# A change to a kernel

A Trainium2 kernel in raw Bass. Each change is traced through the code before it is run; then its result is given, and at the end why.

## The inputs

From the reference program:

~~~python
D_MODEL = 2048
BATCH = 1
SEQ = 256
DEPTH = 2
HEAD_DIM = 64
N_MIX_HEADS = D_MODEL // HEAD_DIM
A_HEADS = N_MIX_HEADS // 4
A_KV_HEADS = A_HEADS // 4
B_HEADS = N_MIX_HEADS // 4
C_HEADS = N_MIX_HEADS - A_HEADS - B_HEADS
C_KV_HEADS = C_HEADS // 4
A_W = A_HEADS * HEAD_DIM
A_KV_W = A_KV_HEADS * HEAD_DIM
B_W = B_HEADS * HEAD_DIM
C_W = C_HEADS * HEAD_DIM
C_KV_W = C_KV_HEADS * HEAD_DIM
MIX_WIDTH = A_W + B_W + C_W
IN_SIZES = [A_W, A_KV_W, A_KV_W, B_W, B_W, B_W, C_W, C_KV_W, C_KV_W]
IN_WIDTH = sum(IN_SIZES)
IN_SPLITS = [int(v) for v in np.cumsum(IN_SIZES)[:-1]]
WINDOW = 128
A_BLOCK = 128
T5_BUCKETS = 32
T5_MAX_DIST = 128
GRID_W = 64
NA_ROWS_MAX = 8
NA_COLS = 16
NA_QCOLS = 16
C_BLOCK = 128
ROPE_THETA = 10000.0
D_FF = 4 * D_MODEL
EPS = 1e-6
MASK_VALUE = -1e30
EXPAND = 2
D_INNER = EXPAND * D_MODEL
CONV_K = 4
LRU_WIDTH = D_INNER // 2
LRU_BLOCKS = 16
LRU_BLOCK = LRU_WIDTH // LRU_BLOCKS
LRU_C = 8.0
MLSTM_WIDTH = D_INNER - LRU_WIDTH
SSD_GROUPS = 8
def setup_inputs(seed=0):
    out = dict(first_inputs(seed))
    for name, value in second_inputs(seed + 1).items():
        if name != "x":
            out[name + "_2"] = value
    return out
def setup_inputs(seed=0):
    import zlib
    import numpy as np
    out = dict(_drawn_inputs(seed))
    spreads = {}
    factors = {'a_sink': 8.0,
     'c_q_gain': 4.127,
     'c_k_gain': 3.989,
     'out_gain_a': 4.043,
     'out_gain_b': 3.976,
     'e_lru_ba_2': 30.56,
     'e_lru_bx_2': 8.0,
     'e_conv_m_b_2': 5.682,
     'e_m_norm_2': 5.722,
     'o_conv_b_2': 3.556,
     'out_gain_c': 3.868,
     'e_conv_l_b_2': 3.041}
    for name, (base, spread) in spreads.items():
        noise = np.random.default_rng([zlib.crc32(name.encode()), seed]).standard_normal(out[name].shape)
        drawn = base * np.exp(spread * noise) if base else spread * noise
        out[name] = __import__('jax').numpy.asarray(drawn.astype(out[name].dtype))
    for name, factor in factors.items():
        out[name] = (out[name] * factor).astype(out[name].dtype)
    return out
~~~

## The kernel

This version passes the check below. Parts that the changes do not touch are left out, as marked.

~~~python
from contextlib import ExitStack
import numpy as np
import concourse.bass as bass
from concourse import mybir
F32 = mybir.dt.float32
F32R = mybir.dt.float32r
ACT = mybir.ActivationFunctionType
ALU = mybir.AluOpType
AX = mybir.AxisListType
P = 128
S = 256
D = 2048
KT = D // P
DEPTH = 2
DFF = 4 * D
DH = 64
# ... lines 17 to 20 left out
GC = 256
TK = KT // 2
SLOTS = 4
A_H, A_KV, B_H, C_H, C_KV = 8, 2, 8, 16, 4
# ... lines 25 to 29 left out
M_V = 512
# ... lines 31 to 33 left out
class Tally:
    def __init__(self):
        self.at = {}
    def __getitem__(self, name):
        return self.at.get(name, 0)
    def done(self, **counts):
        for name, n in counts.items():
            self.at[name] = self[name] + n
class Own:
    def __init__(self, eng, sem):
        self.eng, self.sem, self.n, self.ahead = eng, sem, 0, 0
# ... lines 45 to 47 left out
    def wait(self):
        self.eng.wait_ge(self.sem, self.n + self.ahead)
# ... lines 50 to 65 left out
        own.ahead = 0
        own.n = n0 + steps * (end - start)
def wait(eng, sem, value):
    if isinstance(value, int) and value <= 0:
        return
    eng.wait_ge(sem, value)
def stages():
    out = [dict(kind="load"), dict(kind="bias_a")]
    for l in range(DEPTH):
        out.append(dict(kind="bias_b", l=l))
        out.append(dict(kind="norm", gain=("norm_mix", l)))
        out.append(dict(kind="gemm", w=("w_in", l), k0=0, c0=0, ng=15, act=0, evac="store", dst="qkv"))
        out.append(dict(kind="rope", l=l))
        out.append(dict(kind="attend", l=l))
        out.append(dict(kind="mix", l=l))
        out.append(dict(kind="gemm", w=("w_o", l), k0=0, c0=0, ng=8, act=1, evac="resid"))
        out.append(dict(kind="norm", gain=("norm_mlp", l)))
# ... lines 83 to 85 left out
    out.append(dict(kind="norm_x", gain=("norm_final", None)))
    e_in, e_out = ("e_w_in_2", 0), ("e_w_out_2", 0)
    out.append(dict(kind="norm", gain=("e_norm_2", 0)))
    out.append(dict(kind="gemm", w=e_in, k0=0, c0=0, ng=8, act=0, evac="store", dst="wide_a"))
    out.append(dict(kind="lru"))
    out.append(dict(kind="gemm", w=e_in, k0=0, c0=2 * D, ng=8, act=0, evac="gate"))
    out.append(dict(kind="gemm", w=e_out, k0=0, c0=0, ng=8, act=1, evac="resid"))
    out.append(dict(kind="gemm", w=e_in, k0=0, c0=D, ng=8, act=0, evac="store", dst="wide_a"))
    out.append(dict(kind="gemm", w=e_in, k0=0, c0=3 * D, ng=8, act=0, evac="silu", dst="wide_b"))
    out.append(dict(kind="mconv"))
    out.append(dict(kind="mproj", parts=["qk", "v"], ng=4))
    out.append(dict(kind="mgates"))
    out.append(dict(kind="mproj", parts=["o"], ng=2))
    out.append(dict(kind="mlstm"))
    out.append(dict(kind="gemm", w=e_out, k0=D, c0=0, ng=8, act=1, evac="resid"))
    o_in, o_out = ("o_w_in_2", 0), ("o_w_out_2", 0)
    out.append(dict(kind="norm", gain=("o_norm_2", 0)))
    out.append(dict(kind="gemm", w=o_in, k0=0, c0=2 * N_DI, ng=8, act=0, evac="store", dst="wide_a"))
    out.append(dict(kind="gemm", w=o_in, k0=0, c0=2 * N_DI + D + N_SSD_H - GC, ng=1, act=0, evac="store", dst="tail"))
    out.append(dict(kind="ssd_pre"))
    for g in range(N_G):
        out.append(dict(kind="gemm", w=o_in, k0=0, c0=N_DI + 512 * g, ng=2, act=0, evac="store", dst="wide_b"))
        out.append(dict(kind="gemm", w=o_in, k0=0, c0=512 * g, ng=2, act=0, evac="silu", dst="wide_z"))
        out.append(dict(kind="ssd", g=g))
        if g % 4 == 3:
            out.append(dict(kind="gemm", w=o_out, k0=D * (g // 4), c0=0, ng=8, act=1, evac="resid"))
    out.append(dict(kind="norm_end", gain=("final_norm_2", None)))
    return out
def number(out):
    g = 0
    gemms = [s for s in out if s["kind"] in ("gemm", "mproj")]
# ... lines 117 to 124 stand in the diff
    for l in range(DEPTH):
        out += [(("norm_mix", l), 16), (("norm_mlp", l), 16), (("out_gain_a", l), 4), (("out_gain_b", l), 4),
                (("out_gain_c", l), 8), (("c_q_gain", l), 1), (("c_k_gain", l), 1)]
# ... lines 128 to 133 left out
def shape_constants():
# ... lines 135 to 140 left out
    swap = np.zeros((P, P), np.float32)
    swap[partner, f] = 1.0
# ... lines 143 to 164 left out
def build(nc, A, out, pick=None):
    plan = number(stages() if not pick else pick(stages()))
    first_gemm = next(s for s in plan if s["kind"] == "gemm")
    scr_a = nc.dram_tensor("scr_a", (A_H, P, 512), F32, kind="Internal").ap()
    scr_b = [nc.dram_tensor(f"scr_b{l}", (B_H * 7, 64, 128), F32, kind="Internal").ap() for l in range(DEPTH)]
    with ExitStack() as ctx:
        sems = {}
        def sem(name):
            if name not in sems:
                sems[name] = ctx.enter_context(nc.semaphore(name))
            return sems[name]
        def sb(name, shape, dt=F32, c=None):
# ... lines 177 to 184 left out
        eps = sb("eps", [P, 1])
        ones = sb("ones", [P, P])
        ident = sb("ident", [P, P])
        headsum = sb("headsum", [P, P])
        swap = sb("swap", [P, P])
        cos = sb("cos", [P, S])
# ... lines 191 to 196 left out
        vectors, n_rows = {}, 0
        for key, shape in vector_rows():
            vectors[key] = (n_rows, shape)
            n_rows += shape
        n_row_tiles = (n_rows + P - 1) // P
        columns = sb("columns", [P, n_rows])
        def column(key, k=0, n=1):
# ... lines 204 to 226 left out
        staged = sb("staged", [P, 2, 3, S])
        sq = sb("sq", [P, 2, 2, S])
        mx = sb("mx", [P, 2, 2, 2, 4])
# ... lines 230 to 238 stand in the diff
                 "tail": staged[:, 0, 0:2, :]}
        block = ctx.enter_context(nc.Block())
        def counts(s):
# ... lines 242 to 277 left out
            if k == "ssd":
                return dict(conved=2, sig=2, s_x=2, s_xt=2, s_cb=1, s_xdt=2, s_cbm=1, s_a=8, s_e=8, s_w=8, s_m=8, s_y=8,
                            s_g=1, s_sq=1, s_ss=1, s_std=1, u_ready=1, u_hi=1, act_ready=1)
            if k == "rope":
                return dict(r_sq=10, r_sum=10, r_std=10, r_n=10, r_rot=10, r_out=10)
            if k == "attend":
                return dict(v_turned=16, scored=32, p_turned=32, pv=16, v_in=16, s_in=16, expd=32,
# ... lines 285 to 291 stand in the diff
                body((s["ng"] - 1) // 2, (s["ng"] - 1) % 2)
                return
# ... lines 294 to 300 stand in the diff
            if s["ng"] % 2:
                body(n, 0)
        flat = {n: t[:, :, :].rearrange("p a b -> p (a b)") for n, t in (("std", std), ("rstd", rstd), ("big", big))}
        stdf, rstdf, bigf = flat["std"], flat["rstd"], flat["big"]
        squares = staged[:, :, :, :].rearrange("p a b c -> p (a b c)")[:, 0:4 * S]
# ... lines 306 to 323 left out
        def conv(own, dve, to, src, w, b, ft, tiles, last=None):
# ... lines 325 to 346 left out
        def _(sp):
            T = Tally()
            def weight_group(s, p, c):
                G = s["G0"] + c
                if s["kind"] == "mproj":
                    for j in range(2):
                        slot = 2 * (G % 2) + j
                        sp.wait_ge(sem("lo_ready"), 2 * (G + 2 * p) + j - SLOTS + 1)
                        part, h = mproj_tiles(s)[2 * (2 * p + c) + j]
                        w = A[f"e_w_{part}_2"][0]
                        for a in range(2):
                            src = w[h + a] if part in "qk" else w[h][:, a * GC:a * GC + GC]
# ... lines 359 to 362 left out
                w = A[s["w"][0]]
                w = w[s["w"][1]]
                for j in range(2):
                    slot = 2 * (G % 2) + j
                    wait(sp, sem("lo_ready"), 2 * (G + 2 * p) + j - SLOTS + 1)
# ... lines 368 to 373 stand in the diff
            for c in range(2):
                weight_group(first_gemm, 0, c)
            for s in plan:
                if s["kind"] in ("gemm", "mproj"):
                    n = s["ng"] // 2
                    if s["kind"] == "gemm":
# ... lines 380 to 389 left out
                if s["kind"] == "attend":
                    sp.wait_ge(sem("evacuated"), T["evacuated"])
                    sp.wait_ge(sem("rpb_out"), 16 * (s["l"] + 1))
                    for i in range(16):
# ... lines 394 to 400 left out
                        if i == 8:
                            sp.wait_ge(sem("r_out"), T["r_out"])
                        wait(sp, sem("scored"), T["scored"] + 2 * (i - 1))
                        st = staged[:, i % 2]
                        sg = sem(f"staged{i % 2}")
                        sp.dma_start(st[:, 0, :], qkv[:, q, :]).then_inc(sg, 16)
                        for e in range(2):
                            sp.dma_start(st[DH * e:DH * e + DH, 1, :],
                                         qkv[DH * kh[e]:DH * kh[e] + DH, k, :]).then_inc(sg, 16)
                            sp.dma_start(st[DH * e:DH * e + DH, 2, :],
                                         qkv[DH * vh[e]:DH * vh[e] + DH, v, :]).then_inc(sg, 16)
                if s["kind"] == "lru":
                    for n in range(KT):
                        if n == 0:
                            sp.wait_ge(sem("scored"), T["scored"])
                            sp.wait_ge(sem("v_turned"), T["v_turned"])
                        wait(sp, sem("gates"), n - 1)
                        for j, name in enumerate(("e_lru_wa_2", "e_lru_wx_2")):
                            sp.dma_start(staged[:, n % 2, j, 0:P], A[name][0, n]).then_inc(sem(f"lru_w{n % 2}"), 16)
                if s["kind"] == "mgates":
                    sp.wait_ge(sem("gates"), T["gates"])
                    sp.dma_start(wif.rearrange("p (k n) -> p k n", n=8),
                                 A["e_w_if_2"][0].rearrange("(k p) n -> p k n", p=P)).then_inc(sem("wif_in"), 16)
                if s["kind"] == "norm_end":
                    for i in range(8):
                        sp.wait_ge(sem("turned_out"), T["turned_out"] + i + 1)
# ... lines 427 to 429 left out
                    sp.wait_ge(sem("out_stored"), 16 * 8)
                T.done(**counts(s))
        @block.gpsimd
        def _(pool):
            T = Tally()
            for s in plan:
# ... lines 436 to 461 stand in the diff
                    pool.dma_start(small[0:8, 0:1], A["e_b_if_2"].rearrange("a b -> b a")
                                   ).then_inc(sem("const_dma"), 16)
                    pool.dma_start(small[DH:P, 1:2], A["o_dt_bias_2"].rearrange("a b -> b a")
                                   ).then_inc(sem("const_dma"), 16)
                    pool.dma_start(small[DH:P, 2:3], A["o_a_log_2"].rearrange("a b -> b a")
                                   ).then_inc(sem("const_dma"), 16)
                    pool.dma_start(skip[0:32, 0:2], A["o_d_skip_2"][0].rearrange("(a b) -> a b", b=2)
                                   ).then_inc(sem("const_dma"), 16)
                    pool.dma_start(prob[0:32, 0, 0, 0, 0:A_H], A["t5_table"]).then_inc(sem("t5_in"), 16)
                    pool.dma_start(probT[0:32, :, :, :].rearrange("p a b c -> p (a b c)")[:, 0:512],
                                   A["c_bucket"]).then_inc(sem("t5_in"), 16)
                    pool.dma_start(prob[0:A_H, 1, 0, :, :].rearrange("p a b -> p (a b)"),
                                   A["c_window"]).then_inc(sem("t5_in"), 16)
                if s["kind"] == "bias_a":
# ... lines 476 to 479 left out
                    for qt in range(2):
                        src = bass.AP(tensor=scr_a.tensor, offset=255 - P * qt, ap=[[511, P], [512 * P, A_H], [1, S]])
                        pool.dma_start(bias_a[:, :, qt, :], src).then_inc(sem("bias_a_in"), 16)
                if s["kind"] == "bias_b":
# ... lines 484 to 493 left out
                    for qt in range(2):
                        for rl in range(2):
                            for h in range(B_H):
                                src = bass.AP(tensor=scr_b[l].tensor, offset=(h * 7 + 3 - 2 * qt - rl) * 64 * P + 63,
                                              ap=[[127, 64], [64 * P, 4], [1, 64]])
                                pool.dma_start(bias_b[64 * rl:64 * rl + 64, h, qt, :].rearrange(
                                    "p (r c) -> p r c", c=64), src).then_inc(sem("bias_b_in"), 16)
                    pool.wait_ge(sem("bias_b_in"), 16 * 32 * (l + 1))
                    pool.wait_ge(sem("const_dma"), 16 * N_CONST)
# ... lines 503 to 515 left out
        def _(act):
            T = Tally()
            own = Own(act, sem("act_step"))
            def high_parts(G, p, halves=None):
                for j in range(2):
                    slot = 2 * (G % 2) + j
                    act.wait_ge(sem(f"raw{slot}"), 16 * (G // 2 + 1 + p))
                    if halves is not None:
# ... lines 524 to 533 stand in the diff
                if k in ("norm", "mix", "norm_x", "norm_end"):
                    wait(act, sem("evacuated"), T["evacuated"])
                    act.wait_ge(sem("x_in"), T["x_in"])
                    wait(act, sem("normed"), T["normed"])
                    if k == "mix":
                        act.wait_ge(sem("o_in"), T["o_in"])
                    src = o_raw if k == "mix" else x
# ... lines 541 to 544 left out
                    act.wait_ge(sem("const"), 2)
                    for j, n in enumerate((512, 512, 1024) if k == "mix" else (D,)):
                        act.wait_ge(sem("summed"), T["summed"] + ((2, 4, 8)[j] if k == "mix" else 8))
# ... lines 548 to 554 left out
                    elif k != "norm_x":
                        dst = act1 if k == "mix" else act0
# ... lines 557 to 561 left out
                if k == "gemm":
                    def group(p, c):
# ... lines 564 to 566 left out
                        if s["evac"] in ("gate", "silu"):
                            act.wait_ge(sem("evacuated"), s["G0"] + c + 2 * p + 1)
# ... lines 569 to 576 left out
                if k == "rope":
                    act.wait_ge(sem("evacuated"), T["evacuated"])
                    for n in range(10):
# ... lines 580 to 583 left out
                        act.activation(std[:, n % 2, :], ps[:, 4 + n % 2, 0:S], ACT.Sqrt, bias=eps[:, :],
                                       scale=1.0 / DH).then_inc(sem("r_std"), 1)
                if k == "attend":
# ... lines 587 to 596 left out
                    def exps(i, par, kind):
# ... lines 598 to 603 left out
                        if kind == "c":
                            for e in range(2):
                                act.wait_ge(sem("scored"), T["scored"] + 2 * i + e + 1)
                                wait(act, sem("p_turned"), T["p_turned"] + 2 * (i - 2) + e + 1)
                                act.activation(prob[:, par, e].rearrange("p a b -> p (a b)"), ps[:, 4 + e, :],
                                               ACT.Copy, scale=SCALE).then_inc(sem("s_in"), 1)
                        for e in range(2):
                            act.wait_ge(sem("maxed"), T["maxed"] + 2 * i + e + 1)
                            for qt in range(2):
                                ins = act.activation(prob[:, par, e, qt, :], prob[:, par, e, qt, :], ACT.Exp,
                                                     bias=mx[:, par, e, qt, 1:2], accum_out=mx[:, par, e, qt, 2:3])
                                if kind == "a":
                                    ins = act.activation(snk[:, par, e, qt:qt + 1],
                                                         sink[:, s["l"], bass.ds(2 * i + e, 1)], ACT.Exp,
                                                         bias=mx[:, par, e, qt, 1:2])
# ... lines 619 to 631 left out
                if k == "lru":
# ... lines 633 to 635 left out
                    act.activation(stdf[:, KT:2 * KT], stdf[:, 0:KT], ACT.Exp, scale=-1.0).then_inc(sem("lam_exp"), 1)
                    def gates(j):
                        for par in range(2):
                            n = 2 * j + par
                            act.wait_ge(sem("gates"), T["gates"] + n + 1)
                            act.activation(tile(wide_1[:, 1], n), ps[:, 4 + par, 0:S], ACT.Sigmoid,
                                           bias=columns[:, bass.ds(vectors["e_lru_ba_2", 0][0] + n, 1)])
                            act.activation(tile(wide_b, n), ps[:, 4 + par, S:2 * S], ACT.Sigmoid,
                                           bias=columns[:, bass.ds(vectors["e_lru_bx_2", 0][0] + n, 1)]
# ... lines 645 to 649 left out
                    def taus(j):
                        for a in range(2):
                            n = 2 * j + a
                            own.then(act.activation(tile(wide_1[:, 0], n), tile(wide_1[:, 1], n), ACT.Exp,
                                                    scale=lru_c[:, 1, bass.ds(n, 1)]))
                            ins = act.activation(tile(wide_1[:, 1], n), tile(wide_1[:, 1], n), ACT.Tanh,
                                                 scale=lru_c[:, 0, bass.ds(n, 1)])
                        ins.then_inc(sem("tau"), 1)
                    engine_loop(act, own, 0, KT // 2, 2, taus)
                    def roots(j):
                        act.wait_ge(sem("q_ready"), T["q_ready"] + j + 1)
                        q = wide_1[:, 1, bass.ds(2 * j, 2), :]
                        act.activation(q, q, ACT.Sqrt).then_inc(sem("rooted"), 1)
# ... lines 663 to 678 left out
                if k == "mproj":
                    for i in range(s["ng"]):
                        G = s["G0"] + i + 1
# ... lines 682 to 685 left out
                if k == "mgates":
                    act.wait_ge(sem("f4"), 1)
                    own.then(act.activation(std[0:4, 1, :], ps[0:4, 5, 0:S], ACT.Abs))
                    act.activation(std[0:4, 2, :], std[0:4, 1, :], ACT.Exp, scale=-1.0).then_inc(sem("f_exp"), 1)
# ... lines 690 to 693 left out
                if k == "mlstm":
                    act.wait_ge(sem("evacuated"), T["evacuated"])
                    act.activation(vT[:, :, :], vT[:, :, :], ACT.Sigmoid).then_inc(sem("o_sig"), 1)
                    for h in range(M_H):
                        act.wait_ge(sem("m_e"), h + 1)
                        own.then(act.activation(stdf[:, 0:384], stdf[:, 0:384], ACT.Exp, scale=-1.0))
                        act.activation(stdf[:, 512:768], ps[:, 1, S:2 * S], ACT.Exp, scale=-1.0).then_inc(sem("m_w"), 1)
                        act.wait_ge(sem("m_num"), h + 1)
                        act.activation(rstdf[:, 512:768], ps[:, 2, 0:S], ACT.Abs).then_inc(sem("m_abs"), 1)
# ... lines 703 to 709 stand in the diff
                                       ).then_inc(sem("u_hi"), 1)
                if k == "ssd_pre":
                    act.wait_ge(sem("d_x"), 1)
                    own.then(act.activation(stdf[up, S:2 * S], stdf[up, 0:S], ACT.Abs))
                    act.activation(small[up, 3:4], small[up, 2:3], ACT.Exp)
                    act.activation(stdf[up, 2 * S:3 * S], stdf[up, S:2 * S], ACT.Exp, scale=-1.0
# ... lines 716 to 724 left out
                if k == "ssd":
# ... lines 726 to 731 left out
                    for e in range(8):
                        h, w = 8 * g + e, big[:, e % 2, :]
                        act.wait_ge(sem("s_e"), T["s_e"] + e + 1)
                        act.activation(w[:, P:2 * P], ps[:, 4 + e % 2, P:2 * P], ACT.Exp, bias=col_l[:, h:h + 1])
                        diag = w.rearrange("p (a t) -> p a t", a=2)[:, :, 0:P]
                        act.activation(diag, diag, ACT.Exp).then_inc(sem("s_w"), 1)
                    act.wait_ge(sem("s_g"), T["s_g"] + 1)
# ... lines 739 to 745 stand in the diff
                                   ACT.Copy).then_inc(sem("u_hi"), 1)
                T.done(**counts(s))
        @block.vector
        def _(dve):
# ... lines 750 to 758 left out
            for s in plan:
# ... lines 760 to 772 left out
                if k in ("norm", "mix", "norm_x", "norm_end"):
                    groups = [(0, 4), (4, 8), (8, 16)] if k == "mix" else [(0, 16)]
                    wait(dve, sem("evacuated"), T["evacuated"])
                    wait(dve, sem("act_ready"), T["act_ready"])
# ... lines 777 to 782 left out
                    src = o_raw if k == "mix" else x
                    dst = act1 if k == "mix" else act0
                    dve.wait_ge(sem("columns_in"), 1)
                    def low(i):
                        dve.wait_ge(sem("act_hi"), T["act_hi"] + i + 1)
                        dve.tensor_tensor(dst[:, 2 * i:2 * i + 2, 1, :], big[:, i % 2].rearrange(
                            "p (a t) -> p a t", a=2), dst[:, 2 * i:2 * i + 2, 0, :].bitcast(F32), ALU.subtract
                            ).then_inc(sem("act_ready"), 1)
                    for i in range(8):
                        if k not in ("norm_x", "norm_end") and i >= 2:
                            dve.wait_ge(sem("act_ready"), T["act_ready"] + i - 1)
# ... lines 794 to 804 left out
                if k == "gemm":
                    def group(p, c):
                        if s["next"] is not None or not (isinstance(p, int) and 2 * p + c == s["ng"] - 1):
                            low_parts(s["G0"] + c + 1, p)
                        G = s["G0"] + c
# ... lines 810 to 816 left out
                        if s["evac"] == "relu2":
                            wait(dve, sem("act_ready"), T["act_ready"] + 2 * p + c)
                        if s["evac"] == "gate":
                            wait(dve, sem("act_ready"), T["act_ready"] + 2 * p + c)
# ... lines 821 to 829 left out
                            dve.tensor_tensor(views[s["dst"]][:, bass.ds(ft, 2), :], major, t1, ALU.add
                                              ).then_inc(sem("evacuated"), 1)
                        elif s["evac"] == "relu2":
# ... lines 833 to 838 left out
                            dve.tensor_tensor(act1[:, bass.ds(ft, 2), 1, :], t1,
                                              act1[:, bass.ds(ft, 2), 0, :].bitcast(F32), ALU.subtract
                                              ).then_inc(sem("act_ready"), 1)
                        elif s["evac"] in ("gate", "silu"):
# ... lines 843 to 848 left out
                                dve.tensor_tensor(views[s["dst"]][:, bass.ds(ft, 2), :], t2, sg, ALU.mult
                                                  ).then_inc(sem("gated"), 1)
                            else:
# ... lines 852 to 855 left out
                                dve.tensor_tensor(act1[:, bass.ds(ft, 2), 1, :], t1,
                                                  act1[:, bass.ds(ft, 2), 0, :].bitcast(F32), ALU.subtract
                                                  ).then_inc(sem("act_ready"), 1)
                    if s["evac"] == "gate":
                        dve.wait_ge(sem("scanned"), T["scanned"])
                    pairs_of_groups(dve, own, s, STEPS[s["evac"]], group, ahead=True)
# ... lines 862 to 868 left out
                        dve.scalar_tensor_tensor(qn, qkv[:, QC + n, :], column(("c_q_gain" if n < 8 else "c_k_gain", s["l"])),
                                                 rstd[:, n % 2, :], ALU.mult, ALU.mult).then_inc(sem("r_n"), 1)
# ... lines 871 to 876 left out
                if k == "attend":
                    def softmax(i, par, kind):
                        wait(dve, sem("inverted"), T["inverted"] + 2 * (i - 1))
                        for e in range(2):
# ... lines 881 to 884 left out
                            else:
                                dve.wait_ge(sem("scored"), T["scored"] + 2 * i + e + 1)
                                wait(dve, sem("p_turned"), T["p_turned"] + 2 * (i - 2) + e + 1)
                                bias = bias_a if kind == "a" else bias_b
# ... lines 889 to 906 left out
                    dve.wait_ge(sem("const_dma"), 16 * N_CONST)
# ... lines 908 to 915 left out
                if k == "lru":
# ... lines 917 to 926 left out
                    def convs(j):
                        for par in range(2):
                            n = 2 * j + par
                            conv(own, dve, tile(wide_1[:, 0], n), tile(wide_a, n), ("e_conv_l_w_2", 0),
                                 ("e_conv_l_b_2", 0), n, KT, sem("conved"))
# ... lines 932 to 975 left out
                                              ).then_inc(sem("act_ready"), 1)
                            wait(dve, sem("act_ready"), T["act_ready"] + 2 * i)
# ... lines 978 to 988 left out
                                              ).then_inc(sem("act_ready"), 1)
                    engine_loop(dve, own, 0, 4, 14, two)
                if k == "mproj":
                    dve.wait_ge(sem("act_ready"), T["act_ready"])
                    tt = bigf.rearrange("p (a t) -> p a t", a=4)
                    for i in range(s["ng"]):
                        if i + 1 < s["ng"] or s["next"] is not None:
                            low_parts(s["G0"] + i + 1, 0)
                        for j in range(2):
                            part, h = mproj_tiles(s)[2 * i + j]
                            at = {"q": 2 * h, "k": 8 + 2 * h}.get(part, 4 * h)
                            dst = (wide_a if part in "qk" else vT)[:, at:at + 4, :]
                            dve.wait_ge(sem("evacuated"), s["G0"] + i)
                            wait(dve, sem("m_out"), T["m_out"] + i + j)
                            dve.wait_ge(sem("multiplied"), 2 * (s["G0"] + i) + j + 1)
# ... lines 1004 to 1027 left out
                if k == "mlstm":
# ... lines 1029 to 1031 left out
                    for h in range(M_H):
                        dve.wait_ge(sem("act_ready"), T["act_ready"] + h)
# ... lines 1034 to 1069 left out
                        dve.tensor_tensor(act1[:, 4 * h:4 * h + 4, 1, :], hb,
                                          act1[:, 4 * h:4 * h + 4, 0, :].bitcast(F32), ALU.subtract
                                          ).then_inc(sem("act_ready"), 1)
# ... lines 1073 to 1101 left out
                if k == "ssd":
# ... lines 1103 to 1107 left out
                    dve.wait_ge(sem("act_ready"), T["act_ready"])
# ... lines 1109 to 1122 left out
                    for c in range(2):
                        dve.wait_ge(sem("s_xt"), T["s_xt"] + c + 1)
                        dve.tensor_tensor(x_tok[:, c, :].rearrange("p (e d) -> p e d", e=8),
                                          ps[:, c, :].rearrange("p (e d) -> p e d", e=8),
                                          col_dt[:, c * DH + 8 * g:c * DH + 8 * g + 8].unsqueeze(2).broadcast_to(
                                              [P, 8, DH]), ALU.mult).then_inc(sem("s_xdt"), 1)
# ... lines 1129 to 1160 left out
                    dve.wait_ge(sem("s_std"), T["s_std"] + 1)
# ... lines 1162 to 1175 left out
                    dve.tensor_tensor(act1[:, q, 1, :], bigf.rearrange("p (a t) -> p a t", a=4),
                                      act1[:, q, 0, :].bitcast(F32), ALU.subtract).then_inc(sem("act_ready"), 1)
                T.done(**counts(s))
        @block.tensor
        def _(pe):
            T = Tally()
# ... lines 1182 to 1194 stand in the diff
                        for kt in range(2):
                            for tt in range(2):
                                xt = bias_b[:, 4 * tt:4 * tt + 4].rearrange("p h q t -> p (h q t)")
                                n = 2 * i + kt
# ... lines 1199 to 1204 stand in the diff
                              probT[0:32].rearrange("p a b c -> p (a b c)")[:, 0:512], start=True, stop=True
# ... lines 1206 to 1211 stand in the diff
                        pe.wait_ge(sem("squared"), T["squared"] + i + 1)
                        for kt in range(2):
                            n = 2 * i + kt
                            j = next(a for a, (u, v) in enumerate(groups) if u <= n < v)
                            ins = pe.matmul(ps[:, 4 + j, 0:S], ones[:, :], sq[:, i % 2, kt, :],
                                            start=(n == groups[j][0]), stop=(n == groups[j][1] - 1))
                        ins.then_inc(sem("summed"), 1)
                    if k == "norm_end":
                        wait(pe, sem("evacuated"), T["evacuated"])
                        pe.wait_ge(sem("normed"), T["normed"] + 8)
                        for i in range(8):
                            tt, c = i // 4, i % 4
                            wait(pe, sem("turned_out"), T["turned_out"] + i - 3)
                            for f in range(4):
                                ins = pe.transpose(ps[:, i % 4, f * P:f * P + P],
                                                   x[:, 4 * c + f, tt * P:tt * P + P], ident[:, :])
# ... lines 1228 to 1234 stand in the diff
                        wait(pe, sem("evacuated"), G + 2 * p - 1)
                        for j in range(2):
# ... lines 1237 to 1242 stand in the diff
                                              a[:, kt, :, :].rearrange("p a t -> p (a t)"),
                                              start=(kt == 0), stop=False)
# ... lines 1245 to 1251 stand in the diff
                        pe.wait_ge(sem("r_sq"), T["r_sq"] + n + 1)
                        wait(pe, sem("r_std"), T["r_std"] + n - 1)
                        pe.matmul(ps[:, 4 + n % 2, 0:S], headsum[:, :], sq[:, n % 2, 0, :], start=True, stop=True
# ... lines 1255 to 1316 left out
                if k == "mproj":
                    pe.wait_ge(sem("evacuated"), T["evacuated"])
                    pe.wait_ge(sem("act_ready"), T["act_ready"])
# ... lines 1320 to 1322 left out
                    for t, (part, h) in enumerate(mproj_tiles(s)):
# ... lines 1324 to 1328 left out
                        for i in range(4):
                            for f in range(4):
                                kt = 4 * (h + (f // 2 if part in "qk" else 0)) + i
# ... lines 1332 to 1337 left out
                if k == "mgates":
# ... lines 1339 to 1342 left out
                    for kt in range(32):
                        src = wide_a[:, kt, :] if kt < 16 else vT[:, kt - 16, :]
# ... lines 1345 to 1361 left out
                if k == "mlstm":
# ... lines 1363 to 1365 left out
                    for h in range(M_H):
# ... lines 1367 to 1384 left out
                        for f in range(4):
                            at, c = 512 * h + P * f, (f % 2) * S
                            pe.matmul(ps[:, 4 + f // 2, c:c + S], v_tok[:, 0, at:at + P], w0, start=True, stop=False)
                            ins = pe.matmul(ps[:, 4 + f // 2, c + P:c + S], v_tok[:, 1, at:at + P], w1,
                                            start=False, stop=True)
# ... lines 1390 to 1396 stand in the diff
                    pe.wait_ge(sem("evacuated"), T["evacuated"])
                    pe.wait_ge(sem("d_rows"), 1)
                    for n, src in enumerate((bigf[up, 0:P], bigf[up, P:S], decays[:, 0:P], decays[:, P:S],
                                             bigf[up, S:S + P])):
                        pe.transpose(ps[:, 7, n * DH:n * DH + DH], src, ident[up, DH:P])
                    pe.transpose(ps[:, 7, 384:416], staged[0:32, 1, 0, 0:P], ident[0:32, 0:32]
                                 ).then_inc(sem("d_turned"), 1)
                if k == "ssd":
# ... lines 1405 to 1413 left out
                    for c in range(2):
                        for f in range(4):
                            ins = pe.transpose(ps[:, c, f * P:f * P + P], wide_b[:, f, c * P:c * P + P], ident[:, :])
                        ins.then_inc(sem("s_xt"), 1)
                    def decay_rows(e):
                        if e >= 2:
                            pe.wait_ge(sem("s_w"), T["s_w"] + e - 1)
# ... lines 1421 to 1426 stand in the diff
                    for e in range(8):
                        pe.wait_ge(sem("s_m"), T["s_m"] + e + 1)
                        to = ps[DH * (e % 2):DH * (e % 2) + DH, 6 + e // 4]
                        c = ((e // 2) % 2) * S
                        w = sq[:, e % 2].rearrange("p a b -> p (a b)")
                        pe.matmul(to[:, c:c + S], x_tok[:, 0, e * DH:e * DH + DH], w[:, 0:S], start=True, stop=False)
                        pe.matmul(to[:, c + P:c + S], x_tok[:, 1, e * DH:e * DH + DH], w[:, S:S + P],
                                  start=False, stop=True).then_inc(sem("s_y"), 1)
                        if e + 2 < 8:
# ... lines 1436 to 1442 stand in the diff
CONSTANTS = ["c_ident", "c_headsum", "c_swap", "c_cos", "c_sin", "c_bucket", "c_window", "c_cols", "c_causal"]
def kernel(**inputs):
    import concourse.bacc as bacc
    from concourse.bass_utils import run_bass_kernel_spmd as run
    nc = bacc.Bacc("TRN2", target_bir_lowering=False, num_devices=1)
    arrays, A = {}, {}
    given = {name: np.ascontiguousarray(a) for name, a in inputs.items()}
    given.update(shape_constants())
    for name, a in given.items():
        arrays[f"in_{name}"] = a
        A[name] = nc.dram_tensor(f"in_{name}", a.shape, F32, kind="ExternalInput").ap()
# ... lines 1454 to 1457 left out
~~~

## The check

Each version is built for the chip and then run in the instruction-level simulator with its race detector on. The run must end, and the outputs must be finite and agree with the reference within bounds. A version can fail by a data race, a semaphore race, a deadlock, NaN or inf, wrong values, a read of memory that it has not written, or a refusal by the build. The simulator fills memory that was never written with NaN and refuses most reads of bytes that still belong to an earlier tile. The race detector takes semaphore waits and drains, with what follows from them, as order. Queue order serves between TensorE's matmuls and transposes, except in the row-tile case below; on another engine it does not order a compute instruction's write after an earlier compute instruction's read, whatever the distance. It also counts as data races, when nothing orders them, two engines on one PSUM bank and 32-partition quadrant, reads included; two matmuls from different row tiles of one tiling mode into one bank and quadrant; and two Pool instructions in which different Q7 cores both read or both write the same 16 partitions, the cores being counted from each operand's start partition. A wait on an engine's compute instruction covers its earlier compute instructions. Most reads of SBUF or PSUM bytes last written under another tensor's name are refused, padding included.

## Change 1, to the kernel above

~~~diff
--- before.py
+++ after.py
@@ -117,8 +117,13 @@
     for s, after in zip(gemms, gemms[1:] + [None]):
         s["G0"], s["next"] = g, after
         g += s["ng"]
-    for s in out:
-        s["tokens_out"] = s["kind"] == "norm_end"
+    for before, s in zip(out, out[1:]):
+        if s["kind"] != "gemm":
+            continue
+        if before["kind"] in ("norm", "mix") or before.get("evac") in ("relu2", "gate"):
+            s["fresh"] = 2
+        elif before["kind"] in ("mlstm", "ssd") and s["act"] == 1:
+            s["fresh"] = 4
     return out
 def vector_rows():
     out = []
@@ -230,9 +235,9 @@
         snk = sb("snk", [P, 2, 2, 2])
         ps = ctx.enter_context(nc.psum_tensor("ps", [P, 8, 512], F32))
         vrows = o_raw[:, 0:(n_row_tiles + 1) // 2, :].rearrange("p a (b c) -> p (a b) c", c=P)
-        N_CONST = 7 + DEPTH + 4
+        N_CONST, N_VEC = 6 + DEPTH + 4, 0
         for key, (at, n) in vectors.items():
-            N_CONST += 2 if key[0] in ("c_q_gain", "c_k_gain") else (at + n - 1) // P - at // P + 1
+            N_VEC += 2 if key[0] in ("c_q_gain", "c_k_gain") else (at + n - 1) // P - at // P + 1
         wide_a = bias_a[:, :, :, :].rearrange("p h q t -> p (h q) t")
         wide_b = bias_b[:, :, :, :].rearrange("p h q t -> p (h q) t")
         views = {"qkv": qkv, "wide_a": wide_a, "wide_b": wide_b, "wide_z": wide_b[:, 4:8, :],
@@ -285,7 +290,7 @@
                             pT_in=32, o_in=16, maxed=32, inverted=32, p_normed=32)
             return {}
         STEPS = {"store": 1, "resid": 1, "relu2": 1, "gate": 2, "silu": 1}
-        def pairs_of_groups(eng, own, s, steps, body, ahead=False):
+        def pairs_of_groups(eng, own, s, steps, body, ahead=False, apart=False):
             n = s["ng"] // 2
             if ahead and (s["next"] is None or s["next"]["kind"] == "mproj"):
                 pairs_of_groups(eng, own, dict(s, ng=s["ng"] - 1), steps, body)
@@ -294,7 +299,7 @@
             def both(p):
                 body(p, 0)
                 body(p, 1)
-            first = 1 if s["G0"] == 0 and n else 0
+            first = 1 if (s["G0"] == 0 or apart) and n else 0
             if first:
                 both(0)
             engine_loop(eng, own, first, n, 2 * steps, both)
@@ -368,6 +373,7 @@
                     src = w[s["k0"] + j * TK * P:s["k0"] + (j + 1) * TK * P, bass.ds(s["c0"] + (2 * p + c) * GC, GC)]
                     sp.dma_start(raw[:, slot, :].rearrange("p (k n) -> p k n", n=GC),
                                  src.rearrange("(k p) n -> p k n", p=P)).then_inc(sem(f"raw{slot}"), 16)
+            sp.dma_start(ident[:, :], A["c_ident"]).then_inc(sem("ident_in"), 16)
             for tt in range(2):
                 sp.dma_start(bias_b[:, 4 * tt:4 * tt + 4].rearrange("p h q t -> p (h q t)"),
                              A["x"][0, tt * P:tt * P + P, :]).then_inc(sem("x_dma"), 16)
@@ -436,26 +442,9 @@
                 if s["kind"] == "load":
                     pool.memset(eps[:, :], EPS).then_inc(sem("const"), 1)
                     pool.memset(ones[:, :], 1.0).then_inc(sem("const"), 1)
-                    for dst, name in ((ident, "c_ident"), (headsum, "c_headsum"), (swap, "c_swap"), (cos, "c_cos"),
+                    for dst, name in ((headsum, "c_headsum"), (swap, "c_swap"), (cos, "c_cos"),
                                       (sin, "c_sin"), (cols, "c_cols"), (causal, "c_causal")):
                         pool.dma_start(dst[:, :], A[name]).then_inc(sem("const_dma"), 16)
-                    for key, (at, n) in vectors.items():
-                        v = A[key[0]]
-                        v = v if key[1] is None else v[key[1]]
-                        if len(v.shape) > 1:
-                            v = v.rearrange("a b -> (a b)")
-                        for copy in range(2 if v.shape[0] == DH else 1):
-                            done = 0
-                            while done < n:
-                                r, m = (at + done) % P, min(n - done, P - (at + done) % P)
-                                if v.shape[0] == DH:
-                                    dst = vrows[r:r + 1, (at + done) // P, DH * copy:DH * copy + DH]
-                                    src = v.rearrange("(a b) -> a b", a=1)
-                                else:
-                                    dst = vrows[r:r + m, (at + done) // P, :]
-                                    src = v[done * P:(done + m) * P].rearrange("(a b) -> a b", b=P)
-                                pool.dma_start(dst, src).then_inc(sem("const_dma"), 16)
-                                done += m
                     for l in range(DEPTH):
                         pool.dma_start(sink[:, l, :], A["a_sink"][l:l + 1, :].broadcast_to([P, A_H])
                                        ).then_inc(sem("const_dma"), 16)
@@ -524,10 +513,27 @@
                         act.wait_ge(sem(f"raw_half{slot}"), 16 * (halves // 2 + 1))
                     wait(act, sem("multiplied"), 2 * (G + 2 * p) + j - 1)
                     act.activation(whi[:, j, :], raw[:, slot, :], ACT.Copy).then_inc(sem("hi_ready"), 1)
-            high_parts(0, 0)
             for s in plan:
                 k = s["kind"]
                 if k == "load":
+                    for key, (at, n) in vectors.items():
+                        v = A[key[0]]
+                        v = v if key[1] is None else v[key[1]]
+                        if len(v.shape) > 1:
+                            v = v.rearrange("a b -> (a b)")
+                        for copy in range(2 if v.shape[0] == DH else 1):
+                            done = 0
+                            while done < n:
+                                r, m = (at + done) % P, min(n - done, P - (at + done) % P)
+                                if v.shape[0] == DH:
+                                    dst = vrows[r:r + 1, (at + done) // P, DH * copy:DH * copy + DH]
+                                    src = v.rearrange("(a b) -> a b", a=1)
+                                else:
+                                    dst = vrows[r:r + m, (at + done) // P, :]
+                                    src = v[done * P:(done + m) * P].rearrange("(a b) -> a b", b=P)
+                                act.dma_start(dst, src).then_inc(sem("vectors_dma"), 16)
+                                done += m
+                    high_parts(0, 0)
                     act.wait_ge(sem("vectors_turned"), 1)
                     act.activation(columns[:, :], ps[:, 0:2, :].rearrange("p a b -> p (a b)")[:, 0:n_rows], ACT.Copy
                                    ).then_inc(sem("columns_in"), 1)
@@ -703,7 +709,7 @@
                         act.wait_ge(sem("m_h"), h + 1)
                         act.activation(squares, bigf, ACT.Square).then_inc(sem("m_sq"), 1)
                         act.wait_ge(sem("m_ss"), h + 1)
-                        act.activation(stdf[:, 0:S], ps[:, 3, 0:S], ACT.Sqrt, bias=eps[:, :], scale=1.0 / M_V
+                        act.activation(stdf[:, 0:S], ps[:, 6, 0:S], ACT.Sqrt, bias=eps[:, :], scale=1.0 / M_V
                                        ).then_inc(sem("m_std"), 1)
                         act.wait_ge(sem("u_ready"), T["u_ready"] + h + 1)
                         act.activation(act1[:, 4 * h:4 * h + 4, 0, :], bigf.rearrange("p (a t) -> p a t", a=4), ACT.Copy
@@ -739,7 +745,7 @@
                     act.activation(squares, wide_b[:, 12:16, :].rearrange("p a t -> p (a t)"), ACT.Square
                                    ).then_inc(sem("s_sq"), 1)
                     act.wait_ge(sem("s_ss"), T["s_ss"] + 1)
-                    act.activation(stdf[:, 0:S], ps[:, 3, 0:S], ACT.Sqrt, bias=eps[:, :], scale=1.0 / 512
+                    act.activation(stdf[:, 0:S], ps[:, 4, 0:S], ACT.Sqrt, bias=eps[:, :], scale=1.0 / 512
                                    ).then_inc(sem("s_std"), 1)
                     act.wait_ge(sem("u_ready"), T["u_ready"] + 1)
                     act.activation(act1[:, 4 * (g % 4):4 * (g % 4) + 4, 0, :], bigf.rearrange("p (a t) -> p a t", a=4),
@@ -1182,13 +1188,7 @@
             for s in plan:
                 k = s["kind"]
                 if k == "load":
-                    pe.wait_ge(sem("const_dma"), 16 * N_CONST)
-                    pe.wait_ge(sem("const"), 2)
-                    for j in range(n_row_tiles):
-                        m = min(P, n_rows - P * j)
-                        ins = pe.transpose(ps[:, j // 4, (j % 4) * P:(j % 4) * P + m], vrows[0:m, j, :],
-                                           ident[0:m, 0:m])
-                    ins.then_inc(sem("vectors_turned"), 1)
+                    pe.wait_ge(sem("ident_in"), 16)
                     pe.wait_ge(sem("x_dma"), 32)
                     for i in range(8):
                         wait(pe, sem("x_in"), 2 * (i - 4) + 2)
@@ -1199,6 +1199,12 @@
                                 ins = pe.transpose(ps[:, 4 + i % 4, kt * S + tt * P:kt * S + tt * P + P],
                                                    xt[:, n * P:n * P + P], ident[:, :])
                         ins.then_inc(sem("xt"), 1)
+                    pe.wait_ge(sem("vectors_dma"), 16 * N_VEC)
+                    for j in range(n_row_tiles):
+                        m = min(P, n_rows - P * j)
+                        ins = pe.transpose(ps[:, j // 4, (j % 4) * P:(j % 4) * P + m], vrows[0:m, j, :],
+                                           ident[0:m, 0:m])
+                    ins.then_inc(sem("vectors_turned"), 1)
                 if k == "bias_a":
                     pe.wait_ge(sem("t5_in"), 48)
                     pe.matmul(ps[0:A_H, 3, :], prob[0:32, 0, 0, 0, 0:A_H],
@@ -1206,6 +1212,7 @@
                               ).then_inc(sem("t5_rows"), 1)
                 if k in ("norm", "mix", "norm_x", "norm_end"):
                     wait(pe, sem("deviated"), T["deviated"])
+                    pe.wait_ge(sem("const"), 2)
                     pe.wait_ge(sem("x_in"), T["x_in"])
                     groups = [(0, 4), (4, 8), (8, 16)] if k == "mix" else [(0, 16)]
                     for i in range(8):
@@ -1228,7 +1235,9 @@
                             ins.then_inc(sem("turned"), 1)
                 if k == "gemm":
                     a = acts[s["act"]]
-                    pe.wait_ge(sem("act_ready"), T["act_ready"])
+                    fresh = s.get("fresh")
+                    if not fresh:
+                        pe.wait_ge(sem("act_ready"), T["act_ready"])
                     def group(p, c):
                         G = s["G0"] + c
                         b = 2 * (G % 2)
@@ -1237,6 +1246,8 @@
                             pe.wait_ge(sem("lo_ready"), 2 * (G + 2 * p) + j + 1)
                             for i in range(TK):
                                 kt = TK * j + i
+                                if fresh and isinstance(p, int) and p == 0 and c == 0 and kt % fresh == 0:
+                                    pe.wait_ge(sem("act_ready"), T["act_ready"] - (KT - kt) // fresh + 1)
                                 for f in range(2):
                                     w = slice(i * GC + f * P, i * GC + f * P + P)
                                     pe.matmul(ps[:, b + f, :], whi[:, j, w],
@@ -1245,7 +1256,7 @@
                                     ins = pe.matmul(ps[:, b + f, S:2 * S], wlo[:, j, w], a[:, kt, 0, :],
                                                     start=False, stop=(kt == KT - 1))
                             ins.then_inc(sem("multiplied"), 1)
-                    pairs_of_groups(pe, None, s, 0, group)
+                    pairs_of_groups(pe, None, s, 0, group, apart=bool(fresh))
                 if k == "rope":
                     pe.wait_ge(sem("evacuated"), T["evacuated"])
                     for n in range(10):
@@ -1390,7 +1401,7 @@
                         ins.then_inc(sem("m_num"), 1)
                         pe.wait_ge(sem("m_sq"), h + 1)
                         for f in range(4):
-                            ins = pe.matmul(ps[:, 3, 0:S], ones[:, :], squares[:, f * S:f * S + S],
+                            ins = pe.matmul(ps[:, 6, 0:S], ones[:, :], squares[:, f * S:f * S + S],
                                             start=(f == 0), stop=(f == 3))
                         ins.then_inc(sem("m_ss"), 1)
                 if k == "ssd_pre":
@@ -1421,6 +1432,7 @@
                         h = 8 * g + e
                         pe.matmul(ps[:, 4 + e % 2, 0:S], ident[up, DH + h % DH:DH + h % DH + 1].broadcast_to([DH, P]),
                                   decays, start=True, stop=True).then_inc(sem("s_a"), 1)
+                    wait(pe, sem("s_std"), T["s_std"])
                     decay_rows(0)
                     decay_rows(1)
                     pe.wait_ge(sem("s_xdt"), T["s_xdt"] + 2)
@@ -1436,7 +1448,7 @@
                             decay_rows(e + 2)
                     pe.wait_ge(sem("s_sq"), T["s_sq"] + 1)
                     for f in range(4):
-                        ins = pe.matmul(ps[:, 3, 0:S], ones[:, :], squares[:, f * S:f * S + S],
+                        ins = pe.matmul(ps[:, 4, 0:S], ones[:, :], squares[:, f * S:f * S + S],
                                         start=(f == 0), stop=(f == 3))
                     ins.then_inc(sem("s_ss"), 1)
                 T.done(**counts(s))
~~~

### Trace

1. Hunks in order.
- `number`: drops `tokens_out`; sets `fresh` to 2 or 4 on some gemms.
- Constants: `N_CONST` becomes 6 + DEPTH + 4, and the vectors move to `N_VEC`.
- `pairs_of_groups`: `apart` unrolls pair 0.
- sp: loads `ident` under `ident_in`.
- pool: loses the `ident` and vector DMAs. act: issues the vector DMAs under `vectors_dma`, then `high_parts(0, 0)`.
- mlstm: sum bank 3 becomes 6, for ACT and PE. ssd: bank 3 becomes 4, with a PE wait on `s_std`.
- PE load: drops the `const_dma` and `const` waits, waits for `ident_in`, and turns vectors after x. PE norm: waits `const` 2.
- PE gemm: `act_ready` is waited for in pieces, inside the first group.

2. `N_CONST` against its DMAs. The tuple has headsum, swap, cos, sin, cols, causal: 6. The sinks give 2, and `e_b_if_2`, `o_dt_bias_2`, `o_a_log_2`, skip give 4. The sum is 12, as the constant says. `N_VEC` keeps the old formula per key (2 for head gains, otherwise row tiles crossed), and the moved loop issues that many. No wait asks for too much.

3. Could load deadlock? ACT issues DMAs, runs `high_parts(0, 0)` on `raw`, then waits `vectors_turned`. PE first does the x transposes in eight rounds, with `x_in` at 2*(i-4)+2: none for i=0..2, then 2 at i=4 and 8 at i=7. If ACT made `x_in`, PE and ACT would block each other. After its `vectors_turned` wait the ACT load branch holds only the columns copy before `if k in ("norm", ...)`, so `x_in` comes from elsewhere. PE then waits `vectors_dma` and turns into banks 0 and 1; x uses banks 4 to 7. An ACT DMA into SBUF is legal. `ident` is read only after `ident_in` 16. No cycle appears.

4. Do the `fresh` thresholds match the tiles? After a norm, `low(i)` adds one per two tiles, eight in all. At kt=0 the wait is T-8+1, at kt=8 T-4+1, at kt=14 T. relu2 and gate add one per group of two tiles, eight groups, with the same values. For mlstm, `act1[:, 4 * h:4 * h + 4, ...]` gives one per head: kt=0 waits T-3 and kt=12 waits T. For ssd each g adds one, and act1 gets its four tiles at 4*(g%4); g=0..3 match T-3..T. An ssd followed by a `wide_b` gemm has act 0, hence no `fresh`, and waits T. Each printed increment is DVE's, on the low-part write that depends on the high part. Values and semaphore order close.

5. Does `apart` cover the piecewise waits? With ng=8, n=4: pair 0 is static, then the loop covers 1..3. With ng=15, n=7: pair 0, loop 1..6, then `body(n, 0)`. `isinstance(p, int) and p == 0 and c == 0` holds in the first group, and PE waits T by its last tiles, ahead of c=1. The odd tail has p=7, so it does not repeat the waits. Closed.

6. Do early gemm matmuls collide on PSUM? They write banks 0..3. Norm sums use bank 4, mix 4..6. In mlstm, ACT's read of the sum bank is now bank 6. Head 3's ACT reads of banks 1 and 2 precede its Square on the queue, and PE waits that `m_sq` before its last `m_ss`. In ssd, x turns in banks 0 and 1 are read before `s_xdt`, which PE awaits. Bank 4's last decay read ends before `s_sq`. The next ssd writes bank 4 after `wait(pe, sem("s_std"), T["s_std"])`. The norm_end write to bank 4 follows the gemm that waited all `act_ready`, later than `s_std`. Other mlstm uses of bank 6 may stand in left-out lines; no printed line shows one.

7. The removed PE `const_dma` wait ordered more than ident and the vectors. `const` is replaced: norm waits 2 before `ones`. The other PE reads of pool DMAs under `const_dma` are `headsum` and `swap`. In rope PE runs `pe.wait_ge(sem("evacuated"), ...)`, `pe.wait_ge(sem("r_sq"), ...)`, `wait(pe, sem("r_std"), ...)`, then `pe.matmul(..., headsum[:, :], sq[...])`. Is the headsum DMA ordered before this?

8. Candidate chains for n=0. `columns_in` now descends from `vectors_dma` and `ident_in`, no longer from `const_dma`. `evacuated` comes from DVE's gemm, whose inputs are act_ready, weights and columns. ACT's printed rope wait is on `evacuated`; `r_std` at n=0 is a non-positive wait. The pool waits `const_dma` in bias_b, yet no printed line carries an increment after it to PE, ACT or DVE before rope. DVE's printed `const_dma` wait is in attend, after rope.

9. One more chain: PE waits `t5_in` 48 in bias_a, and those DMAs were issued on the pool queue after headsum. By the Trainium skill's DMA page, completion is not FIFO per issuing engine, and only a DMA's own full increment says that its data landed. So `t5_in` does not order headsum. In practice the transfer should land long before rope, so values should stay right, but the detector counts missing order. Lines around 580-583 (ACT) and 760-772 (DVE) are left out, and a `const_dma` wait there would restore the chain.

10. The same loss touches `cos`, `sin` and `swap`. DVE's rope lines 862-868 and 871-876 are left out, and a wait there could cover these three. It would not cover headsum at n=0, which is read before any `r_n`.

11. `tokens_out` is read on no printed line, so its removal closes on what is visible. Bank, count and deadlock suspicions closed above. The first fault to be met on the printed lines is the headsum read in rope of layer 0, unordered with its pool DMA since the PE wait on `const_dma` went. The forecast is a data race, with the left-out waits as the main reason for doubt.

Verdict before the run: it fails with a data race (chance of passing: 45 in 100).

### Result

The version passed the check.

## Why change 1 passed

A near version failed with a data race:

~~~text
PsumBankConflict: PSUM bank conflict (core 0): Activation READ(ps) and the earlier PE WRITE(ps) both use PSUM bank 3, partitions 0-31, and nothing orders them: the earlier instruction is PE instruction #17343 and engine Activation is only synchronized with PE instructions through #17324.
Prior Instruction I-21812 :  PE Matmult out=[dt.float32@ps_set+1536:[[4096, 128], [1, 512]]] in=[dt.float32r@act1_set+2048:[[8192, 128], [1, 512]], dt.float32r@whi_set+1152:[[4096, 128], [1, 128]]] start_tensor_calc=False stop_tensor_calc=False tile_size=(128, 128) tile_position=(0, 0) 
[cut]
~~~

From that version to this one:

~~~diff
--- before.py
+++ after.py
@@ -710,5 +710,5 @@
                         act.activation(squares, bigf, ACT.Square).then_inc(sem("m_sq"), 1)
                         act.wait_ge(sem("m_ss"), h + 1)
-                        act.activation(stdf[:, 0:S], ps[:, 3, 0:S], ACT.Sqrt, bias=eps[:, :], scale=1.0 / M_V
+                        act.activation(stdf[:, 0:S], ps[:, 6, 0:S], ACT.Sqrt, bias=eps[:, :], scale=1.0 / M_V
                                        ).then_inc(sem("m_std"), 1)
                         act.wait_ge(sem("u_ready"), T["u_ready"] + h + 1)
@@ -746,5 +746,5 @@
                                    ).then_inc(sem("s_sq"), 1)
                     act.wait_ge(sem("s_ss"), T["s_ss"] + 1)
-                    act.activation(stdf[:, 0:S], ps[:, 3, 0:S], ACT.Sqrt, bias=eps[:, :], scale=1.0 / 512
+                    act.activation(stdf[:, 0:S], ps[:, 4, 0:S], ACT.Sqrt, bias=eps[:, :], scale=1.0 / 512
                                    ).then_inc(sem("s_std"), 1)
                     act.wait_ge(sem("u_ready"), T["u_ready"] + 1)
@@ -1402,5 +1402,5 @@
                         pe.wait_ge(sem("m_sq"), h + 1)
                         for f in range(4):
-                            ins = pe.matmul(ps[:, 3, 0:S], ones[:, :], squares[:, f * S:f * S + S],
+                            ins = pe.matmul(ps[:, 6, 0:S], ones[:, :], squares[:, f * S:f * S + S],
                                             start=(f == 0), stop=(f == 3))
                         ins.then_inc(sem("m_ss"), 1)
@@ -1433,4 +1433,5 @@
                         pe.matmul(ps[:, 4 + e % 2, 0:S], ident[up, DH + h % DH:DH + h % DH + 1].broadcast_to([DH, P]),
                                   decays, start=True, stop=True).then_inc(sem("s_a"), 1)
+                    wait(pe, sem("s_std"), T["s_std"])
                     decay_rows(0)
                     decay_rows(1)
@@ -1448,5 +1449,5 @@
                     pe.wait_ge(sem("s_sq"), T["s_sq"] + 1)
                     for f in range(4):
-                        ins = pe.matmul(ps[:, 3, 0:S], ones[:, :], squares[:, f * S:f * S + S],
+                        ins = pe.matmul(ps[:, 4, 0:S], ones[:, :], squares[:, f * S:f * S + S],
                                         start=(f == 0), stop=(f == 3))
                     ins.then_inc(sem("s_ss"), 1)
~~~

The riskiest point is the early gemm start. With `fresh` at 4, PE multiplies at kt=4 once `act_ready` reaches T-2, while the last head or the last ssd stage is still unfinished. The group writes `ps[:, b + f, :]` with `b = 2 * (G % 2)`, so an odd G writes banks 2 and 3.

The near version kept the norm sum in bank 3. Its message fits exactly. Output +1536 is bank 3, act1 +2048 is kt=4, and whi +1152 is 4 * 256 + 128, so f=1. At four matmuls per kt that is the 19th of the gemm, and #17324 + 19 = #17343. So #17324 is the last sum matmul, carrying `s_ss` or `m_ss`, and the ACT read is the `ACT.Sqrt` of the sum. Likely this is ssd: the `tail` gemm with `ng=1` shifts parity.

The rule, from the check and the PSUM page: two engines on one bank and quadrant need order. In the kernel before the change, PE's full `act_ready` wait supplied it, since DVE waits `s_std` first. Here ssd uses `ps[:, 4, 0:S]` and mlstm `ps[:, 6, 0:S]`, outside gemm banks 0 to 3. `wait(pe, sem("s_std"), T["s_std"])` guards the next decay write to bank 4; removing only that wait was not run.

On a chip. No chip run of this version is shown, and a pass in the simulator leaves that open.

The trace in hindsight. Steps 9 and 11 went wrong, and step 10 rests on step 9; what steps 7 and 8 say of the printed lines stands. Step 11 made "unordered with its pool DMA" the forecast. The run reported no such race, so the checker found the headsum read ordered; which line supplies the order is not shown by the run.

Step 9 assumed without checking that `t5_in` cannot cover headsum. It quoted the DMA page's "not FIFO per issuing engine", which stands under HWDGE ordering. These are pool DMAs. The page says that under SWDGE all 16 engines post an increment, each a strongly ordered write behind that engine's earlier writes. The headsum DMA is issued before the t5 ones, and PE waits `t5_in` at 48 in bias_a, before rope. That likely closes it, though the page also tells authors to wait on a DMA's own semaphore for a dependent DMA.

Step 6 closed the bank risk correctly, but without G's parity or the race that the move prevents. The counts in steps 2 and 4 stand. Step 3 left out i=3, where the `x_in` value is 0 and `wait` returns as well; its conclusion is not affected.

To carry over. When a consumer's full wait is split so that matmuls start early, list every other engine's PSUM read that the full wait used to cover, and compare its bank with the early output banks at both parities. When a DMA wait is removed, check whether the remaining waits are on SWDGE or HWDGE transfers before calling the read unordered.
